# A change to a kernel

A Trainium2 kernel in Tile. Each change is traced through the code before it is run; then its result is given, and at the end why.

## The inputs

From the reference program:

~~~python
D_MODEL = 1024
BATCH = 1
SEQ = 2048
DEPTH = 2
N_EVEN = (DEPTH + 1) // 2
N_ODD = DEPTH // 2
DN_ALPHA = (2.0 * DEPTH) ** 0.25
DN_BETA = (8.0 * DEPTH) ** -0.25
RNN_WIDTH = D_MODEL // 2
RNN_HEADS = 8
RNN_HEAD_DIM = RNN_WIDTH // RNN_HEADS
CONV_WIDTH = 4
RG_C = 8.0
MLA_HEADS = 8
MLA_NOPE = 64
MLA_ROPE = 32
MLA_V = 64
MLA_Q_RANK = D_MODEL // 4
MLA_KV_RANK = D_MODEL // 8
MLA_WIDTH = MLA_HEADS * MLA_V
ROPE_THETA = 10000.0
Q_BLOCK = 128
AB_WIDTH = RNN_WIDTH + MLA_WIDTH
AB_IN = RNN_WIDTH + AB_WIDTH + MLA_Q_RANK + MLA_KV_RANK + MLA_ROPE
SSD_INNER = 2 * D_MODEL
SSD_HEAD_DIM = 64
SSD_HEADS = SSD_INNER // SSD_HEAD_DIM
SSD_GROUPS = 4
SSD_STATE = 128
SSD_CHUNK = 128
SSD_CONV_DIM = SSD_INNER + 2 * SSD_GROUPS * SSD_STATE
SSD_IN = SSD_INNER + SSD_CONV_DIM + SSD_HEADS
kernel_name = "hybrid_rglru_mla_ssd_deepnorm"
~~~

The reference program's inputs, by name, type and shape:

~~~text
x: float32 [1, 2048, 1024]
positions: int32 [1, 2048]
ab_w_in: float32 [1, 1024, 1952]
ab_conv_w: float32 [1, 4, 512]
ab_conv_b: float32 [1, 512]
ab_gate_a_w: float32 [1, 8, 64, 64]
ab_gate_a_b: float32 [1, 512]
ab_gate_x_w: float32 [1, 8, 64, 64]
ab_gate_x_b: float32 [1, 512]
ab_lambda: float32 [1, 512]
mla_q_norm: float32 [1, 256]
mla_kv_norm: float32 [1, 128]
mla_w_uq: float32 [1, 256, 768]
mla_w_ukv: float32 [1, 128, 1024]
ab_w_out: float32 [1, 1024, 1024]
ab_ln_g: float32 [1, 1024]
ab_ln_b: float32 [1, 1024]
ssd_w_in: float32 [1, 1024, 5152]
ssd_conv_w: float32 [1, 4, 3072]
ssd_conv_b: float32 [1, 3072]
ssd_dt_bias: float32 [1, 32]
ssd_a_log: float32 [1, 32]
ssd_d: float32 [1, 32]
ssd_norm: float32 [1, 2048]
ssd_w_out: float32 [1, 2048, 1024]
ssd_ln_g: float32 [1, 1024]
ssd_ln_b: float32 [1, 1024]
~~~

## The kernel

This version passes the check below. Parts that the changes do not touch are left out, as marked.

~~~python
import math
from contextlib import ExitStack
import concourse.bass as bass
import concourse.tile as tile
from concourse import mybir
F32 = mybir.dt.float32
F32R = mybir.dt.float32r
I32 = mybir.dt.int32
AF = mybir.ActivationFunctionType
ALU = mybir.AluOpType
AX = mybir.AxisListType
P = 128
# ... lines 13 to 17 left out
NT = SEQ // P
# ... lines 19 to 34 left out
class K:
# ... lines 36 to 39 left out
    def later(self, lag, fn):
        self.defer.append((self.unit + lag, fn))
# ... lines 42 to 60 left out
    def load_at(self, at, slot, src, lag=3, eng=None, rows=None):
# ... lines 62 to 67 left out
        def split():
            dst = self.W[:, slot] if isinstance(slot, int) else slot
            hi, lo = dst[:, 0:1024], dst[:, 1024:2048]
            if rows is not None:
                for k in range(2):
                    h, w = slice(512 * k, 512 * k + 512), rows[:, k:k + 1]
                    nc.scalar.activation(out=hi[:, h], in_=box[0][:, h], func=AF.Copy, scale=w)
                    nc.vector.scalar_tensor_tensor(out=lo[:, h], in0=box[0][:, h], scalar=w, in1=hi[:, h].bitcast(F32),
                                                   op0=ALU.mult, op1=ALU.subtract)
# ... lines 77 to 81 left out
            for k in range(2):
                h = slice(512 * k, 512 * k + 512)
                self.lo(eng[k], lo[:, h], box[0][:, h], hi[:, h])
        self.later(at + lag, split)
        if at:
            self.later(at, read)
# ... lines 88 to 90 left out
        return self.pp.tile([P, 512], F32, tag="ps", name="ps")
    def lo(self, eng, out, src, hi):
        eng.tensor_tensor(out=out, in0=src, in1=hi.bitcast(F32), op=ALU.subtract)
# ... lines 94 to 112 left out
    def run(self):
        nc, tc, A = self.nc, self.tc, self.A
        with ExitStack() as ctx:
            dp = ctx.enter_context(tc.tile_pool(name="dram", bufs=1, space=bass.MemoryType.DRAM))
# ... lines 117 to 128 left out
            D = self.D = {}
# ... lines 130 to 137 left out
            D["cs"] = dp.tile([NT, 32, P], F32, name="d_cs")
            D["tab"] = dp.tile([NCH, 4, P, 4, 5, 8], F32, name="d_tab")
            D["y1"] = dp.tile([NT, P, 16, P], F32, name="d_y1")
            self.pp = ctx.enter_context(tc.tile_pool(name="ps", bufs=8, space=bass.MemoryType.PSUM))
# ... lines 142 to 180 left out
    def layer0(self):
# ... lines 182 to 204 left out
        with ExitStack() as c2:
            self.at = c2.enter_context(tc.tile_pool(name="at", bufs=1))
# ... lines 207 to 209 left out
    def chunk_units(self, c, units, more, done=0):
        nxt = {}
        for u, fn in enumerate(units):
# ... lines 213 to 218 left out
            fn()
# ... lines 220 to 222 left out
    def phase_a1(self):
# ... lines 224 to 277 left out
        def pair(c, q):
# ... lines 279 to 282 left out
            def conv(j, ps):
# ... lines 284 to 288 left out
                nc.scalar.activation(out=o, in_=ps, func=AF.Identity, scale=w(3), bias=v0[:, V_CB + b:V_CB + b + 1])
# ... lines 290 to 294 left out
                def split():
# ... lines 296 to 299 left out
                self.later(2, split)
            def gates(j, hl):
                b = 2 * q + j
                for n, (k, vb) in enumerate((("r", V_BA), ("ig", V_BX))):
                    ps = self.psum()
                    self.mm3(ps, [((wab[:, b, n, 0], wab[:, b, n, 1]), (hl[:, 0], hl[:, 1]))])
                    nc.scalar.activation(out=T[k][:, j], in_=ps, func=AF.Sigmoid,
                                         bias=v0[:, vb + b:vb + b + 1])
# ... lines 308 to 311 left out
            def tail1():
                a, r, ig, xc = (T[k] for k in ("aa", "r", "ig", "xc"))
                for j in range(2):
                    b = 2 * q + j
                    nc.scalar.activation(out=a[:, j], in_=r[:, j], func=AF.Exp, scale=ca[:, b:b + 1])
                for j in range(2):
                    b = 2 * q + j
                    nc.scalar.activation(out=r[:, j], in_=r[:, j], func=AF.Tanh, scale=nca[:, b:b + 1])
# ... lines 320 to 361 left out
    def load_wc(self, s, at=1):
# ... lines 363 to 368 left out
        def split():
# ... lines 370 to 373 left out
        self.later(at + 2, split)
        self.later(at, read)
# ... lines 376 to 379 left out
        ps = self.psum()
        self.mm3(ps, [(self.wblk((2, 3, 6, 7)[b], kb), self.xk(c, kb)) for kb in range(KB)])
# ... lines 382 to 399 left out
    def phase_a2(self):
# ... lines 401 to 406 left out
        def table():
            posf = self.posf
            row = lambda i: self.cst[:, i:i + 32].rearrange("p (o n) -> p o n", o=1).to_broadcast([P, NT, 32])
            ang = p.tile([P, 512], F32, tag="cn", name="cn", bufs=4).rearrange("p (t n) -> p t n", n=32)
            k = p.tile([P, 512], F32, tag="cn", name="cn", bufs=4).rearrange("p (t n) -> p t n", n=32)
            v.tensor_tensor(out=ang, in0=posf.rearrange("p (t o) -> p t o", o=1).to_broadcast([P, NT, 32]), in1=row(C_FREQ),
# ... lines 413 to 431 left out
        def ctile(c, t):
# ... lines 433 to 438 left out
            def post():
# ... lines 440 to 445 left out
                nc.gpsimd.tensor_tensor(out=s[:, 0:2], in0=s[:, 2:4], in1=self.half[:, 0:1].to_broadcast([P, 2]), op=ALU.pow)
                def norm():
                    nc.scalar.activation(out=cn[:, 0:256], in_=ps[:, 0:256], func=AF.Copy, scale=s[:, 0:1])
                    nc.scalar.activation(out=cn[:, 256:384], in_=ps[:, 256:384], func=AF.Copy, scale=s[:, 1:2])
                    nc.scalar.copy(cn[:, 384:416], ps[:, 384:416])
                def turn():
# ... lines 452 to 456 left out
                    v.tensor_tensor(out=cn[:, 384:512].rearrange("p (a b) -> p a b", a=4),
                                    in0=kk[:, 0:1].to_broadcast([P, 4, 32]), in1=kk[:, 1:2].to_broadcast([P, 4, 32]), op=ALU.add)
                self.later(1, norm)
                self.later(3 if c else 5, turn)
# ... lines 461 to 476 left out
        for c in range(NCH):
            gs = [lambda b=b: gate(b, c) for b in range(4)] if c else []
            cs = [lambda t=t: ctile(c, t) for t in range(4)]
            self.chunk_units(c, gs + cs if c else [lambda: None] + cs, c + 1 < NCH, 0 if c else DONE)
            if c == 1:
                self.load_scaled(self.wkv[:, 0], self.wkv[:, 1], A["wkv"], v0[:, V_KN:V_KN + 1], 4)
    def load_scaled(self, dst_hi, dst_lo, src, g, lag):
# ... lines 484 to 486 left out
        def split():
# ... lines 488 to 490 left out
        self.later(lag, split)
# ... lines 492 to 533 left out
    def phase_qkv(self):
# ... lines 535 to 537 left out
        def factors(c):
# ... lines 539 to 542 left out
            for e in range(2):
                nc.scalar.activation(out=t[64 * e:64 * e + 64], in_=pt[0:64], func=AF.Copy, scale=SCALE)
        def qunit(h, c):
# ... lines 546 to 548 left out
            def post():
                qf = p.tile([P, 512], F32, tag="qf", name="qf", bufs=4)
                r, o = (slice(64, 128), slice(0, 64))[::1 - 2 * (h % 2)]
                nc.vector.tensor_tensor(out=qf[r], in0=ps[r], in1=T[c][r], op=ALU.mult)
                nc.scalar.activation(out=qf[o], in_=ps[o], func=AF.Copy, scale=SCALE)
# ... lines 554 to 570 left out
    def load_k(self, pr, kc, e):
        r = slice(64 * e, 64 * e + 64)
        self.nc.sync.dma_start(out=self.ring[r, 4 * e + kc, :].bitcast(F32),
                               in_=self.D["k"][pr, kc, r].bitcast(F32).rearrange("p s n -> p (s n)"))
    def attn_kv(self, i):
        kc, e = divmod(i, 2)
        r = slice(64 - 64 * e, 128 - 64 * e)
# ... lines 578 to 588 left out
    def phase_attn(self):
        nc, A, p, v = self.nc, self.A, self.at, self.nc.vector
# ... lines 591 to 596 left out
        half = lambda e: slice(64 * e, 64 * e + 64)
# ... lines 598 to 602 left out
        def scores(n, i):
# ... lines 604 to 611 left out
            def bank(kc):
# ... lines 613 to 622 left out
                if kc == c:
                    if c:
                        v.tensor_reduce(out=nm, in_=m[:, 0:c + 1], axis=AX.X, op=ALU.min)
                    for b in range(c + 1):
                        self.later(b + EL, lambda b=b: expo(b))
            def expo(b):
                if n not in prob:
                    while ready and ready[0][0] < n - 1:
                        trans()
                    prob[n] = prp.tile([P, 7424], F32, tag="pr", name="pr")
                ps, nw = banks[b]
                o = 512 * c * i + 64 * i * (i + 1) + 512 * b
                acc = m[:, 6 + b:7 + b] if c else ls[:, i:i + 1]
                nc.scalar.activation(out=prob[n][:, o:o + nw], in_=ps[:, 0:nw], func=AF.Exp, bias=nm, accum_out=acc)
                if b == c:
                    if i == 3:
                        ready.extend((n, kb) for kb in range(4 * c + 4))
                    self.later(1, total)
# ... lines 641 to 648 left out
        def trans():
# ... lines 650 to 660 left out
            w = slice(128 * i0, 512)
# ... lines 662 to 718 left out
        while ready or flow or any(d[1].__qualname__.endswith("expo") for d in self.defer):
# ... lines 720 to 740 left out
        ps = self.out0_ps = [self.psum(), self.psum()]
        for hf in range(2):
            self.out0_mm(ps[hf], 0, hf, 0, 4)
            self.tick()
        for hf in range(2):
            self.out0_mm(ps[hf], 0, hf, 4, 8)
# ... lines 747 to 750 left out
    def out0_split(self, tt):
# ... lines 752 to 754 left out
        for k, eng in enumerate((nc.vector, nc.gpsimd)):
            h = slice(512 * k, 512 * k + 512)
# ... lines 757 to 765 left out
    def phase_out0(self, p):
# ... lines 767 to 774 left out
        def unit(tt, half):
# ... lines 776 to 782 left out
            def post():
                x, s = xs[tt]
                self.residual(x, s, ps, half)
                if half:
                    self.later(1, lambda: scale(x, s))
            self.later(2, post)
            def scale(x, s):
                self.layernorm(x, s, gb)
                nc.sync.dma_start(out=D["x1"][tt * P:tt * P + P, :], in_=x)
                self.later(4, lambda: turn(x))
            def turn(x):
                c, t = divmod(tt, 4)
                st = []
                for hf in range(2):
                    pt = self.psum()
                    for j in range(4):
                        kb = 4 * hf + j
# ... lines 800 to 802 left out
                    f = self.xst[:, hf].rearrange("p (j n) -> p j n", j=4)
                    nc.scalar.copy(f, p3)
                    nc.scalar.copy(o[:, :, 0], p3)
                    self.lo(nc.gpsimd, o[:, :, 1], f, o[:, :, 0])
                    st.append(o)
                    nc.sync.dma_start(out=D["x1T"][c, :, 4 * hf:4 * hf + 4, t * 128:t * 128 + 128], in_=f)
                self.later(2, lambda: self.dt_tile(p, tt, st))
        self.dt_setup(p)
        load_x(0)
        for tt in range(NT):
            if tt + 1 < NT:
                load_x(tt + 1)
            if 0 < tt and tt + 1 < NT:
                self.later(1, lambda tt=tt: self.out0_split(tt + 1))
            if 0 < tt and tt + 3 < NT:
                self.later(2, lambda tt=tt: self.out0_load(tt + 3))
            if tt == NT - 2:
                self.load_xk(0, 0, 1)
                self.later(3, lambda: (self.split_xk(0, 0, 1), self.load_xk(0, 4, 5)))
            if tt == NT - 1:
                self.load_xk(0, 2, 3)
                self.later(1, lambda: (self.split_xk(0, 2, 3), self.load_xk(0, 6, 7)))
                self.later(2, lambda: self.split_xk(0, 4, 5))
            if tt in (9, 10):
                self.load_at(0, tt - 1, A["w1"][0, tt - 5])
            if tt == NT - 1:
                self.ssd_weights()
            for half in range(2):
                unit(tt, half)
                self.tick()
    def dt_setup(self, p):
        nc, A = self.nc, self.A
        self.wdt = p.tile([P, KB, 64], F32R, name="wdt", bufs=1)
        st = self.stp.tile([P, KB, 32], F32, tag="st", name="st")
        nc.sync.dma_start(out=st, in_=A["wdt"])
        nc.scalar.copy(self.wdt[:, :, 0:32], st)
        self.lo(nc.vector, self.wdt[:, :, 32:64], st, self.wdt[:, :, 0:32])
        self.dtv = p.tile([P, 2, 32], F32, name="dtv", bufs=1)
        nc.sync.dma_start(out=self.dtv, in_=A["dtv"].partition_broadcast(P))
        nc.scalar.activation(out=self.dtv[:, 1], in_=self.dtv[:, 1], func=AF.Exp)
    def dt_tile(self, p, tt, xt):
        nc = self.nc
        c, t = divmod(tt, 4)
        ps = self.psum()
        for kb in range(KB):
            for s in range(2):
                nc.tensor.matmul(ps[0:64, 0:128], self.wdt[:, kb], xt[kb // 4][:, kb % 4, s], start=(kb == 0 and s == 0),
                                 stop=(kb == KB - 1 and s == 1))
        if t == 0:
            self.dtr = p.tile([P, 4, 32], F32, tag="dr", name="dr")
        dr, d = self.dtr, p.tile([64, P], F32, tag="dq", name="dq")
        def post():
            nc.scalar.copy(d, ps[0:64, 0:128])
            self.later(2, turn)
        def turn():
            pt = self.psum()
            nc.tensor.transpose(pt[:, 0:64], d, self.ident[0:64, 0:64])
            def add():
                o = dr[:, t]
                nc.vector.tensor_tensor(out=o, in0=pt[:, 0:32], in1=self.dtv[:, 0], op=ALU.add)
                nc.vector.tensor_tensor(out=o, in0=o, in1=pt[:, 32:64], op=ALU.add)
                if t == 3:
                    self.dt_chunk(p, c, dr)
            self.later(1, add)
        self.later(1, post)
    def dt_chunk(self, p, c, dr):
        nc, D = self.nc, self.D
        z = p.tile([P, 5, 128], F32, tag="dz", name="dz", bufs=1)
        self.softplus(z, dr.rearrange("p t h -> p (t h)"))
        tab = p.tile([P, 4, 4, 5, 8], F32, tag="dtab", name="dtab", bufs=1)
        tcol = lambda i: tab[:, :, :, i].rearrange("p g t h -> p t g h")
        flat = lambda a: a.rearrange("p (t g h) -> p t g h", t=4, g=4)
        v = nc.vector
        adt, cs, dd, dt = z[:, 0], z[:, 1], z[:, 2], z[:, 4]
        v.tensor_copy(tcol(0), flat(dt))
        v.scalar_tensor_tensor(out=adt.rearrange("p (t h) -> p t h", h=32),
                               in0=dt.rearrange("p (t h) -> p t h", h=32), scalar=-1.0,
                               in1=self.dtv[:, 1:2].to_broadcast([P, 4, 32]), op0=ALU.mult, op1=ALU.mult)
        def sums():
            ps = self.psum()
            nc.tensor.matmul(ps[:, 0:128], self.cst[:, C_TRI:C_TRI + 128], adt, start=True, stop=True)
            nc.tensor.matmul(ps[:, 128:256], self.cst[:, C_ONE:C_ONE + 128], adt, start=True, stop=True)
            v.tensor_copy(cs, ps[:, 0:128])
            v.tensor_copy(tcol(1), flat(ps[:, 0:128]))
            v.tensor_tensor(out=dd, in0=ps[:, 128:256], in1=cs, op=ALU.subtract)
            nc.scalar.activation(out=tcol(4), in_=flat(ps[:, 128:256]), func=AF.Exp)
            nc.scalar.activation(out=tcol(2), in_=flat(cs), func=AF.Exp)
            nc.scalar.activation(out=dd, in_=dd, func=AF.Exp)
            v.tensor_tensor(out=tcol(3), in0=flat(dd), in1=flat(dt), op=ALU.mult)
        def turn():
            pt = self.psum()
            for t in range(4):
                nc.tensor.transpose(pt[0:32, t * 128:t * 128 + 128], cs[:, t * 32:t * 32 + 32], self.ident)
            ct = p.tile([32, 512], F32, tag="dct", name="dct", bufs=1)
            nc.scalar.copy(ct, pt[0:32])
            nc.sync.dma_start(out=D["cs"][4 * c:4 * c + 4].rearrange("t h n -> h t n"),
                              in_=ct.rearrange("h (t n) -> h t n", t=4))
            nc.sync.dma_start(out=D["tab"][c].rearrange("g p t k h -> p g (t k h)"),
                              in_=tab.rearrange("p g t k h -> p g (t k h)"))
        self.later(4, sums)
        self.later(6, turn)
    def wslot(self, s):
        return s if s < 4 else (8, 9, 4, 5, 6, 7)[s - 4]
    def ssd_weights(self):
        A = self.A
        for s, at in ((6, 1), (7, 1), (8, 4), (9, 5), (0, 7), (1, 8), (2, 10), (3, 11)):
            self.load_at(at, self.wslot(s), A["w1"][0, s])
    def xslot(self, kb):
        return self.ring[:, (2 + kb) % 8, :]
    def xstage(self, n, kb):
        if n and kb in (4, 5):
            return self.xst[:, kb - 4]
        return self.ring[:, 8 + kb // 2 % (3 if n else 2), kb % 2 * 512:kb % 2 * 512 + 512].bitcast(F32)
    def load_xk(self, n, *kbs):
        for kb in kbs:
            self.nc.sync.dma_start(out=self.xstage(n, kb), in_=self.D["x1T"][n % NCH, :, kb])
    def split_xk(self, n, *kbs):
        nc = self.nc
        for kb in kbs:
            t, st = self.xslot(kb), self.xstage(n, kb)
            nc.scalar.copy(t[:, 0:512], st)
            self.lo((nc.vector, nc.gpsimd)[kb == 3], t[:, 512:1024], st, t[:, 0:512])
    def phase_ssd(self, ctx):
        self.nring = 10
        nc, A, pc, D, v = self.nc, self.A, self.l1c, self.D, self.nc.vector
        cst = self.cst
        vec = pc.tile([P, 24, 5], F32, name="vec1")
        nc.sync.dma_start(out=vec, in_=A["vec1"])
        halo = pc.tile([P, 6, 3], F32, name="halo1")
        p = h = dsk = None
        blk = lambda g, s: (g * 4 + s - 6) if s >= 6 else (16 + g if s == 4 else 20 + g)
        N = 4 * NCH
        xslot, load_xk, split_xk = self.xslot, self.load_xk, self.split_xk
        zw = lambda kb, s: self.W[:, kb // 2, s * 1024 + (kb % 2) * 512:s * 1024 + (kb % 2) * 512 + 512]
        G, S = {}, {}
        def table(n):
            g, c = divmod(n, NCH)
            t = S[n]["tab"] = p.tile([P, 4, 5, 8], F32, tag="tab", name="tab", bufs=2)
            nc.sync.dma_start(out=t, in_=D["tab"][c, g])
        def conv(g, u, ps, o):
            b = blk(g, 6 + u if u < 4 else u)
            w = lambda k: vec[:, b, k:k + 1]
            nc.scalar.activation(out=o, in_=ps, func=AF.Identity, scale=w(3), bias=w(4))
            def taps():
                for k in range(3):
                    d = 3 - k
                    for dst, src in ((o[:, d:], ps[:, :512 - d]), (o[:, :d], halo[:, u, k:])):
                        v.scalar_tensor_tensor(out=dst, in0=src, scalar=w(k), in1=dst, op0=ALU.mult, op1=ALU.add)
                v.tensor_copy(halo[:, u], ps[:, 509:512])
                self.later(1, lambda: nc.scalar.activation(out=o, in_=o, func=AF.Silu))
            self.later(1, taps)
        def terms(n, s):
            for kb in range(KB):
                t = xslot(kb)
                x = t[:, 0:512], t[:, 512:1024]
                if s < 4:
                    yield tuple(a[:, s * 128:s * 128 + 128] for a in x), (zw(kb, 0), zw(kb, 1))
                else:
                    yield self.wblk(self.wslot(s), kb), x
        def post(n, s, ps):
            g, c = divmod(n, NCH)
            st = S[n]
            if s < 4:
                z = st["z", s] = p.tile([P, 512], F32, tag="z", name="z", bufs=6)
                nc.scalar.activation(out=z, in_=ps, func=AF.Silu)
            elif s >= 6:
                o = st["x", s - 6] = pc.tile([P, 512], F32, tag="xT", name="xT", bufs=7)
                conv(g, s - 6, ps, o)
            else:
                nm = "BC"[s - 4]
                o = st[nm] = pc.tile([P, 512], F32, tag=nm, name=nm, bufs=2)
                conv(g, s, ps, o)
        def pair(n, ss, mid=None, end=None):
            us = [(s, self.psum(), list(terms(n, s))) for s in ss]
            for hf in range(2):
                for s, ps, tm in us:
                    for k in range(4 * hf, 4 * hf + 4):
                        (ah, al), (bh, bl) = tm[k]
                        nc.tensor.matmul(ps, ah, bh, start=(k == 0), stop=False)
                        nc.tensor.matmul(ps, ah, bl, start=False, stop=False)
                        nc.tensor.matmul(ps, al, bh, start=False, stop=(k == KB - 1))
                    if hf and end and s == ss[-1]:
                        end()
                    if hf:
                        self.later(5 if n == 0 and s < 2 else 2, lambda s=s, ps=ps: post(n, s, ps))
                    self.tick()
                if mid and not hf:
                    mid()
        def bc(ap):
            return ap.rearrange("p (h n) -> p h n", h=8)
        hb = lambda a: a.rearrange("p (h o) -> p h o", o=1).to_broadcast([P, 8, 64])
        def step(n, j, t0):
            g, c = divmod(n, NCH)
            tt = 4 * c + j
            first, last = tt == 0, tt == NT - 1
            tok = slice(j * 128, j * 128 + 128)
            R = {}
            def prep():
                if j == 0:
                    table(n)
# ... lines 1003 to 1020 stand in the diff
                for u in range(4):
                    nc.tensor.transpose(px[:, u * 128:u * 128 + 128], st["x", u][:, tok], self.ident)
                pb = R["pb"] = self.psum()
                nc.tensor.transpose(pb[:, 0:128], st["B"][:, tok], self.ident)
                nc.tensor.matmul(pb[:, 128:256], st["B"][:, tok], st["C"][:, tok], start=True, stop=True)
            def spread():
                dt, cs, ecs, dd, cd = R["t"]
                px, pb = R["px"], R["pb"]
                xs = R["xs"] = p.tile([P, 512], F32, tag="xs", name="xs")
                if not last:
                    t1 = R["t1"] = p.tile([P, 512], F32, tag="t1", name="t1")
                    v.tensor_tensor(out=bc(t1), in0=bc(px), in1=hb(dd), op=ALU.mult)
                bh = R["bh"] = p.tile([P, 2, 128], F32R, tag="bh", name="bh")
                nc.scalar.copy(bh[:, 0], pb[:, 0:128])
                cbm = p.tile([P, 128], F32, tag="cbm", name="cbm")
                v.tensor_tensor(out=cbm, in0=pb[:, 128:256], in1=cst[:, C_TRI:C_TRI + 128], op=ALU.mult)
# ... lines 1037 to 1045 stand in the diff
                    self.lo(nc.gpsimd, ch[:, 1], S[n]["C"][:, tok], ch[:, 0])
                v.tensor_tensor(out=bc(xs), in0=bc(px), in1=hb(dsk[:, 8 * g:8 * g + 8]), op=ALU.mult)
            def split():
                if not last:
                    xd = R["xd"] = p.tile([P, 2, 512], F32R, tag="xd", name="xd")
                    nc.scalar.copy(xd[:, 0], R["t1"])
                    self.lo(v, xd[:, 1], R["t1"], xd[:, 0])
                    if not first:
                        nc.gpsimd.tensor_tensor(out=bc(h), in0=bc(h), in1=hb(R["t"][4]), op=ALU.mult)
            def products():
# ... lines 1056 to 1062 stand in the diff
                    hl = G["hl"]
                    po = R["po"] = self.psum()
                    self.mm3(po, [((ch[:, 0], ch[:, 1]), (hl[:, 0], hl[:, 1]))])
                if not last:
                    pst = R["pst"] = self.psum()
                    self.mm3(pst, [((bh[:, 0], bh[:, 1]), (xd[:, 0], xd[:, 1]))])
            def state():
                if first:
                    v.tensor_copy(h, R["pst"])
                elif not last:
                    v.tensor_tensor(out=h, in0=h, in1=R["pst"], op=ALU.add)
                y = R["y"] = p.tile([P, 512], F32, tag="y", name="y", bufs=2)
                if first:
                    v.tensor_tensor(out=y, in0=R["xs"], in1=R["py"], op=ALU.add)
                else:
                    v.tensor_tensor(out=bc(y), in0=bc(R["po"]), in1=hb(R["t"][2]), op=ALU.mult)
                    v.tensor_tensor(out=y, in0=y, in1=R["py"], op=ALU.add)
                    nc.gpsimd.tensor_tensor(out=y, in0=y, in1=R["xs"], op=ALU.add)
                if not last:
                    hl = G["hl"] = p.tile([P, 2, 512], F32R, tag="hl", name="hl")
                    nc.scalar.copy(hl[:, 0], h)
                    self.lo(v, hl[:, 1], h, hl[:, 0])
                nc.gpsimd.tensor_tensor(out=y, in0=y, in1=S[n]["z", j], op=ALU.mult)
# ... lines 1086 to 1092 stand in the diff
            def scale():
                nc.scalar.activation(out=R["y"], in_=R["y"], func=AF.Copy, scale=R["q"][:, 2:3])
            def back():
                y = R["y"]
                pt = R["pt"] = self.psum()
                for u in range(4):
                    nc.tensor.transpose(pt[:, u * 128:u * 128 + 128], y[:, u * 128:u * 128 + 128], self.ident)
            def store():
# ... lines 1101 to 1107 stand in the diff
            nonlocal p, h, dsk
            self.flush_of("phase_out0", "dt_")
            self.o0.close()
            p = ctx.enter_context(self.tc.tile_pool(name="l1", bufs=1))
            dsk = p.tile([P, 32], F32, name="dsk")
            nc.sync.dma_start(out=dsk, in_=A["dsk"].partition_broadcast(P))
            h = p.tile([P, 512], F32, name="h")
        def unit_order(n):
            if n == 0:
                return [4, 5, 6, 7, 8, 9, 0, 1, 2, 3]
            if n == N - 1:
                return [0, 1, 6, 7, 2, 8, 3, 4, 9, 5]
            return [4, 5, 6, 7, 8, 0, 1, 2, 3, 9] if n % NCH == 0 else [4, 5, 0, 6, 1, 7, 2, 8, 3, 9]
        split_xk(0, 6, 7)
        for n in range(N):
            g, c = divmod(n, NCH)
            S[n] = {}
            if n:
                for j in range(4):
                    step(n - 1, j, 5 + 5 * j)
            if c == NCH - 1 and g + 1 < 4:
                for s, at in ((4, 1), (5, 2), (6, 6), (7, 10), (8, 14), (0, 16), (1, 19), (2, 21), (3, 24), (9, 26)):
                    self.load_at(at, self.wslot(s), A["w1"][g + 1, s])
            if n == N - 1:
                self.out1_weights()
            if c == 0:
                self.later(4, lambda: v.memset(halo, 0.0))
            order = unit_order(n)
            for i in range(0, 10, 2):
                more, mid = n + 1 < N, None
                if i == 4:
                    if more:
                        load_xk(n + 1, 0, 1, 2, 3, 4, 5)
                    else:
                        self.out1_y(0)
                if more and i == 8:
                    mid = lambda: (split_xk(n + 1, 0, 1), load_xk(n + 1, 6, 7), split_xk(n + 1, 2, 3), open_l1() if n == 0 else None)
                if not more and i == 8:
                    mid = lambda: (self.out1_split(0), self.out1_y(1))
                pair(n, order[i:i + 2], mid, (lambda: split_xk(n + 1, 4, 5, 6, 7)) if more and i == 8 else None)
        for j in range(4):
            step(N - 1, j, 5 + SP * j)
        self.out1_first()
    def out1_weights(self):
        self.o1w = {}
        self.nw = self.core.tile([P, 16], F32, name="nw")
        self.nc.sync.dma_start(out=self.nw, in_=self.A["nw"])
        for k, (sl, at) in enumerate(((4, 5), (5, 8), (6, 9), (0, 12), (1, 13), (2, 15), (3, 16), (8, 18), (9, 19), (7, 21))):
            self.o1w[k] = self.W[:, sl]
            self.load_at(at, sl, self.A["wo1"][k], rows=self.nw[:, 2 * (k % 8):2 * (k % 8) + 2])
    def out1_y(self, i):
        if i < len(VISITS):
            self.nc.sync.dma_start(out=self.ring[:, 8:10].bitcast(F32).rearrange("p a n -> p (a n)"),
                                   in_=self.D["y1"][VISITS[i][0]].rearrange("p k n -> p (k n)"))
    def out1_split(self, i):
        nc, r = self.nc, 2 + 4 * (i % 2)
        for q in range(2):
            src, hi, lo = self.ring[:, 8 + q].bitcast(F32), self.ring[:, r + q], self.ring[:, (r + 2 + q) % 8]
            nc.scalar.copy(hi, src)
            self.lo(nc.gpsimd if q else nc.vector, lo, src, hi)
    def out1_mm(self, i, half):
        ps = self.psum()
        if half == VISITS[i][1][0] and i + 1 < len(VISITS):
            self.out1_split(i + 1)
            self.out1_y(i + 2)
        for kb in range(16):
            r = 2 + 4 * (i % 2) + kb // 8
            n0 = kb % 8 * 128
            ah, al = self.ring[:, r, n0:n0 + 128], self.ring[:, (r + 2) % 8, n0:n0 + 128]
            w = self.o1w[half * 8 + kb // 2]
            m0 = kb % 2 * 512
            bh, bl = w[:, m0:m0 + 512], w[:, 1024 + m0:1536 + m0]
            self.nc.tensor.matmul(ps, ah, bh, start=(kb == 0), stop=False)
            self.nc.tensor.matmul(ps, ah, bl, start=False, stop=False)
            self.nc.tensor.matmul(ps, al, bh, start=False, stop=(kb == 15))
            if kb % 4 == 3:
                self.tick()
        return ps
    def out1_left(self, i, pool, tag, bufs):
        nc, tt = self.nc, VISITS[i][0]
# ... lines 1188 to 1190 left out
        ps = self.out1_mm(i, 0)
# ... lines 1192 to 1198 left out
    def phase_out1(self):
        nc, A, D = self.nc, self.A, self.D
        with ExitStack() as c1:
# ... lines 1202 to 1213 left out
            def post(tt, half, ps, only):
# ... lines 1215 to 1218 left out
                if half:
                    self.later(1, lambda: scale(tt, x, s))
            def scale(tt, x, s):
# ... lines 1222 to 1225 left out
                for h in (slice(512, 1024), slice(0, 512)):
# ... lines 1227 to 1252 left out
    def layernorm(self, x, s, gb, h=slice(0, DM), eng=None):
        nc, x = self.nc, x[:, h]
        nc.vector.tensor_scalar(out=x, in0=x, scalar1=s[:, 12:13], scalar2=s[:, 15:16], op0=ALU.subtract, op1=ALU.mult)
# ... lines 1256 to 1259 left out
        for k, eng in enumerate((nc.vector, nc.gpsimd)):
            h = slice(512 * k, 512 * k + 512)
            eng.tensor_tensor(out=x[:, h], in0=x[:, h], in1=gb[:, 1, h], op=ALU.add)
    def softplus(self, z, src):
# ... lines 1264 to 1267 left out
        nc.scalar.activation(out=e, in_=t, func=AF.Exp)
# ... lines 1269 to 1349 left out
~~~

## The check

Each version is built for the chip and then run in the instruction-level simulator with its race detector on. The run must end, and the outputs must be finite and agree with the reference within bounds. A version can fail by a data race, a semaphore race, a deadlock, NaN or inf, wrong values, a read of memory that it has not written, or a refusal by the build. The simulator fills memory that was never written with NaN and refuses most reads of bytes that still belong to an earlier tile. Tile gives a tile its slot at its first write; tiles of one tag take their slots in the order in which the code first writes them, while other ready work may be reordered; a deadlock over slots is found when the kernel is built. The race detector takes semaphore waits and drains, with what follows from them, as order. Queue order serves between TensorE's matmuls and transposes, except in the row-tile case below; on another engine it does not order a compute instruction's write after an earlier compute instruction's read, whatever the distance. It also counts as data races, when nothing orders them, two engines on one PSUM bank and 32-partition quadrant, reads included; two matmuls from different row tiles of one tiling mode into one bank and quadrant; and two Pool instructions in which different Q7 cores both read or both write the same 16 partitions, the cores being counted from each operand's start partition. A wait on an engine's compute instruction covers its earlier compute instructions. Most reads of SBUF or PSUM bytes last written under another tensor's name are refused, padding included.

## Change 1, to the kernel above

~~~diff
--- before.py
+++ after.py
@@ -1003,18 +1003,13 @@
                 R["t"] = [S[n]["tab"][:, j, i] for i in range(5)]
                 e = p.tile([P, 8, 128], F32, tag="e", name="e", bufs=2)
                 nc.sync.dma_start(out=e, in_=D["cs"][tt, 8 * g:8 * g + 8].partition_broadcast(P))
-                R["e"] = [e[:, 0:4], e[:, 4:8]]
-            def decay():
+                R["e"] = e
+            def expo():
                 dt, cs, ecs, dd, cd = R["t"]
-                for hf in range(2):
-                    e = R["e"][hf]
-                    for k in range(4):
-                        hd = 4 * hf + k
-                        v.tensor_scalar(out=e[:, k], in0=e[:, k], scalar1=cs[:, hd:hd + 1], scalar2=0.0,
-                                        op0=ALU.subtract, op1=ALU.min)
-            def expo():
-                for e in R["e"]:
-                    nc.scalar.activation(out=e, in_=e, func=AF.Exp)
+                e = R["e"]
+                for hd in range(8):
+                    nc.scalar.activation(out=e[:, hd], in_=e[:, hd], func=AF.Relu, scale=-1.0, bias=cs[:, hd:hd + 1])
+                nc.scalar.activation(out=e, in_=e, func=AF.Exp, scale=-1.0)
             def turn():
                 st = S[n]
                 px = R["px"] = self.psum()
@@ -1037,9 +1032,8 @@
                 self.lo(v, bh[:, 1], pb[:, 0:128], bh[:, 0])
                 xf = R["xf"] = p.tile([P, 512], F32, tag="xf", name="xf")
                 v.tensor_tensor(out=bc(xf), in0=bc(px), in1=hb(dt), op=ALU.mult)
-                for e in R["e"]:
-                    v.tensor_tensor(out=e, in0=e, in1=cbm.rearrange("p (o n) -> p o n", o=1).to_broadcast([P, 4, 128]),
-                                    op=ALU.mult)
+                v.tensor_tensor(out=R["e"], in0=R["e"],
+                                in1=cbm.rearrange("p (o n) -> p o n", o=1).to_broadcast([P, 8, 128]), op=ALU.mult)
                 if not first:
                     ch = R["ch"] = p.tile([P, 2, 128], F32R, tag="ch", name="ch")
                     nc.scalar.copy(ch[:, 0], S[n]["C"][:, tok])
@@ -1056,7 +1050,7 @@
                 bh, ch, xd, xf, hl = (R.get(k) for k in ("bh", "ch", "xd", "xf", "hl"))
                 py = R["py"] = self.psum()
                 for k in range(8):
-                    o, e = slice(k * 64, k * 64 + 64), R["e"][k // 4][:, k % 4]
+                    o, e = slice(k * 64, k * 64 + 64), R["e"][:, k]
                     for r in (slice(0, 64), slice(64, 128)):
                         nc.tensor.matmul(py[r, o], e[:, r], xf[:, o], start=True, stop=True)
                 if not first:
@@ -1086,7 +1080,7 @@
             def norm():
                 y = R["y"]
                 q = R["q"] = p.tile([P, 4], F32, tag="q", name="q", bufs=2)
-                j2 = R["e"][0].rearrange("p k n -> p (k n)")
+                j2 = R["e"][:, 0:4].rearrange("p k n -> p (k n)")
                 nc.scalar.activation(out=j2, in_=y, func=AF.Square, accum_out=q[:, 0:1])
                 nc.gpsimd.tensor_scalar(out=q[:, 1:2], in0=q[:, 0:1], scalar1=1.0 / 512, scalar2=1e-6, op0=ALU.mult, op1=ALU.add)
                 nc.gpsimd.tensor_tensor(out=q[:, 2:3], in0=q[:, 1:2], in1=self.half[:, 0:1], op=ALU.pow)
@@ -1101,7 +1095,7 @@
                 o = p.tile([P, 512], F32, tag="yo", name="yo", bufs=2)
                 nc.scalar.copy(o, R["pt"])
                 nc.sync.dma_start(out=D["y1"][tt, :, 4 * g:4 * g + 4].rearrange("p k n -> p (k n)"), in_=o)
-            for at, fn in ((-4, prep), (-1, decay), (0, expo), (0, turn), (0, spread), (2, split), (4, products), (4, state),
+            for at, fn in ((-4, prep), (-1, expo), (0, turn), (0, spread), (2, split), (4, products), (4, state),
                            (6, norm), (8, scale), (10, back), (10, store)):
                 self.later(t0 + at, fn)
         def open_l1():
~~~

### Trace

**1. The diff, hunk by hunk.**
- Hunk 1, prep: `R["e"]` becomes the whole tile `e` [P, 8, 128], tag `e`, bufs=2, instead of two half views.
- Hunk 1, `decay`: the function is removed. It made eight Vector `tensor_scalar` calls, subtract then min.
- Hunk 1, `expo`: now eight ScalarE Relu calls over `e[:, hd]` with a bias from the `tab` tile, then one Exp over 1024 columns with scale -1.0.
- Hunk 2, spread: two Vector multiplies of [P, 4, 128] become one of [P, 8, 128].
- Hunk 3, products: the matmul's stationary operand is indexed `R["e"][:, k]`.
- Hunk 4, norm: scratch `j2` becomes `R["e"][:, 0:4]`, flattened.
- Hunk 5, schedule: (-1, decay) and (0, expo) become (-1, expo).
- No pool tag, PSUM tile, shape of a tile or DMA is altered.

**2. Is the arithmetic the same?** The old value was exp(min(e - cs, 0)), with `e[:, hd]` holding cs of target token m (column) and `cs[:, hd:hd+1]` holding cs of source token q (partition). The new first stage is Relu(-1.0 * cs_m + cs_q) = max(cs_q - cs_m, 0). The second is Exp(-1.0 * that) = exp(-max(cs_q - cs_m, 0)) = exp(min(cs_m - cs_q, 0)).
Sample: cs_q = -2 and cs_m = -5 give old min(-3, 0) = -3, new Relu(5 - 2) = 3, negated -3. With cs_q = -5 and cs_m = -2, old gives min(3, 0) = 0, new gives Relu(2 - 5) = 0, so exp is 1 both ways. That second case lies below the causal line and is masked by `C_TRI` in `cbm`. The Trainium skill's ScalarE page gives `func(scale * in + bias)` as one fused multiply-add with a single rounding. A product with -1.0 is exact, so the difference rounds just as the subtract did. The argument of Exp is never positive, which rules out overflow to inf. The values agree.

**3. Heads and shapes.** `R["t"]` is `S[n]["tab"][:, j, i]` for i = 0..4, each [P, 8]; `dt, cs, ecs, dd, cd` makes `cs` i = 1, which `tcol(1)` filled with the cumulative sum.
- hd = 0: `e[:, 0]` is [P, 128], bias column 0. The old loop had hf = 0, k = 0, also head 0.
- hd = 5: `e[:, 5]`, bias column 5. Old: hf = 1, k = 1, `e[:, 4:8][:, 1]`, the same column block.
- hd = 7: `e[:, 7]`, column 7. Old: 4 + 3.
The DMA reads `D["cs"][tt, 8 * g:8 * g + 8]`, eight heads of group g, and `tab` comes from `D["tab"][c, g]`, the same group. All eight blocks are covered before the Exp over the full tile, so each block gets exactly one Relu and one Exp.

**4. Are the new operands legal?** Input and output are SBUF F32, the bias is a [P, 1] SBUF F32 column and the scale is an immediate. The printed `AF.Sigmoid, bias=v0[:, vb + b:vb + b + 1]` has that form of bias. Relu is one of the activation functions the ScalarE page lists. An Exp over [P, 8, 128] is 1024 contiguous elements in each partition, far under the engine's 64K SBUF limit. Relu and Exp are both in the exp set, and Relu is filler in every set. The Vector multiply has both inputs in SBUF: `R["e"]` [P, 8, 128], and `cbm` split as o = 1, n = 128 and broadcast to [P, 8, 128]; the output shape matches. Both tiles start at partition 0, so no pair of inputs starts in different quadrants. Nothing here invites a refusal.

**5. Is everything written before the first read at -1?** For j = 0 and t0 = 5, prep is deferred to unit 1 and calls `table(n)`, then the DMA into `e`; expo runs at unit 4. For j = 2, t0 = 15: prep at 11, expo at 14. For j = 3, t0 = 20: prep at 16, expo at 19. `R["t"]` and `R["e"]` exist as Python names each time. The removed decay read the same two tiles at the same -1. Now ScalarE is the reader, and Tile's access history makes it wait on both DMAs. The old decay-to-expo wait between Vector and ScalarE disappears with its producer; what remains is Relu to Exp on ScalarE over the same bytes. Queue order alone would not be enough, but the context records read-after-write and write-after-read dependencies per tile and emits the required waits. No printed line opts out with a critical section.

**6. Could Exp be missed by its readers?** Spread at 0 multiplies `R["e"]` on Vector after the Exp traced at -1, and the two accesses overlap on the one tile, so a wait is placed. `products` at +4 reads `R["e"][:, k]`: k = 0 gives block 0, k = 3 gives block 3 (old `R["e"][0][:, 3]`), k = 4 gives block 4 (old `R["e"][1][:, 0]`), k = 7 gives block 7. `e[:, r]` is then [P, 64] as before. The outputs `py[r, o]` keep full-height contraction over 128 partitions, so they are two column tiles of one row tile.

**7. Slots of tag `e`.** Bufs is 2, so step j's DMA needs the slot of step j-2. With spacing 5, norm of j-2 falls at t0_j - 10 + 6 = t0_j - 4, the same unit as prep of j. Norm was deferred earlier. Does moving ScalarE work forward add a wait cycle? Expo of j at t0_j - 1 needs the DMA, which needs the Square of j-2 at t0_j - 4, which needs y from state at t0_j - 6. All of these precede expo. Across units, each n makes 5 pairs of 4 ticks, 20 ticks, equal to 4 steps of 5, so the spacing stays 5. For the final loop, `SP` is in left-out lines; even so, expo stands where decay already required the same DMA, and neither performs a first write of any tile. The order of first writes is untouched.

**8. Norm's scratch.** `R["e"][:, 0:4]` flattened is [P, 512], contiguous, the bytes of the old first half. Square writes it after the matmuls of step j have read it; the overlap is tracked by the tile. `accum_out` is unchanged.

**9. Names in the deferral queue.** phase_attn loops while some deferred function's qualified name ends in "expo". The SSD `expo` had that name before and is deferred only in phase_ssd. `flush_of("phase_out0", "dt_")` names neither it nor any step function; its body is left out. `decay` is gone from the schedule tuple as well, so no dangling name remains, and no printed line still indexes `R["e"]` as a list.

**10. Weighing.** No fault was found. The riskiest new access is ScalarE reading `cs[:, hd:hd + 1]` and rewriting `e` one unit earlier; prep at -4 with `table(n)` and the `dma_start` into `e` closes it. The sign identity through Relu and the negated Exp is exact. The remaining doubt lies in left-out lines such as `SP` and the deferral body. The forecast is that the version passes.

Verdict before the run: it passes the check (chance of passing: 95 in 100).

### Result

The version passed the check. It also gave the right result on a Trainium2 chip.

## Why change 1 passed

A near version produced NaN or inf:

~~~text
NonfiniteError: dt.float32@e_11682_set+768:[[1024, 128], [1, 128]]_acted has 506 nonfinite elements, 3.08837890625%
~~~

From that version to this one:

~~~diff
--- before.py
+++ after.py
@@ -884,5 +884,5 @@
             nc.tensor.matmul(ps[:, 128:256], self.cst[:, C_ONE:C_ONE + 128], adt, start=True, stop=True)
             v.tensor_copy(cs, ps[:, 0:128])
-            v.tensor_scalar(out=tcol(1), in0=flat(ps[:, 0:128]), scalar1=-1.0, scalar2=None, op0=ALU.mult)
+            v.tensor_copy(tcol(1), flat(ps[:, 0:128]))
             v.tensor_tensor(out=dd, in0=ps[:, 128:256], in1=cs, op=ALU.subtract)
             nc.scalar.activation(out=tcol(4), in_=flat(ps[:, 128:256]), func=AF.Exp)
@@ -1006,8 +1006,9 @@
                 R["e"] = e
             def expo():
-                dt, ncs, ecs, dd, cd = R["t"]
+                dt, cs, ecs, dd, cd = R["t"]
                 e = R["e"]
                 for hd in range(8):
-                    nc.scalar.activation(out=e[:, hd], in_=e[:, hd], func=AF.Exp, bias=ncs[:, hd:hd + 1])
+                    nc.scalar.activation(out=e[:, hd], in_=e[:, hd], func=AF.Relu, scale=-1.0, bias=cs[:, hd:hd + 1])
+                nc.scalar.activation(out=e, in_=e, func=AF.Exp, scale=-1.0)
             def turn():
                 st = S[n]
@@ -1019,5 +1020,5 @@
                 nc.tensor.matmul(pb[:, 128:256], st["B"][:, tok], st["C"][:, tok], start=True, stop=True)
             def spread():
-                dt, ncs, ecs, dd, cd = R["t"]
+                dt, cs, ecs, dd, cd = R["t"]
                 px, pb = R["px"], R["pb"]
                 xs = R["xs"] = p.tile([P, 512], F32, tag="xs", name="xs")
@@ -1032,7 +1033,6 @@
                 xf = R["xf"] = p.tile([P, 512], F32, tag="xf", name="xf")
                 v.tensor_tensor(out=bc(xf), in0=bc(px), in1=hb(dt), op=ALU.mult)
-                v.scalar_tensor_tensor(out=R["e"], in0=R["e"], scalar=1.0,
-                                       in1=cbm.rearrange("p (o n) -> p o n", o=1).to_broadcast([P, 8, 128]),
-                                       op0=ALU.min, op1=ALU.mult)
+                v.tensor_tensor(out=R["e"], in0=R["e"],
+                                in1=cbm.rearrange("p (o n) -> p o n", o=1).to_broadcast([P, 8, 128]), op=ALU.mult)
                 if not first:
                     ch = R["ch"] = p.tile([P, 2, 128], F32R, tag="ch", name="ch")
~~~

The easiest place to break is the exponential on the non-causal side, where source `q` is later than target `m`. There `cs_m - cs_q` is positive and can be large. The code decides the case: `func=AF.Relu, scale=-1.0, bias=cs[:, hd:hd + 1]` forms max(cs_q - cs_m, 0), and `func=AF.Exp, scale=-1.0` then sees an argument of at most 0, so every result lies in [0, 1] before the `cbm` multiply.

The near version ran `func=AF.Exp, bias=ncs[:, hd:hd + 1]`, with `ncs` the negated sums, on the unclamped difference. It clamped only afterwards, by `op0=ALU.min` with scalar 1.0 in `spread`. The message names an `e` tile at offset 768 with a [128, 128] pattern and the suffix `_acted`: 768 is 6 × 128, so head 6. The count of 506 out of 16384 is 3.088 percent. The check stopped on the activation result, likely the Exp output itself, before the min could help. By the code, min(inf, 1) would be 1, so whether that version gives a right result on a chip is open (not run).

The changed order of readers is safe too: the DMA into `e`, `table(n)`, the eight Relu calls, the Exp and the multiply share tracked tiles, and Tile emits the waits.

The trace in hindsight. Step 2 decided it: it derived max(cs_q - cs_m, 0), worked both signs, and stated that "The argument of Exp is never positive", which is exactly what the near version lacked. Recounted: prep, expo and norm units, 5 pairs of 4 ticks as 20, heads 0, 5 and 7, and blocks 3 and 4 all stand. Step 7 (`SP`) and step 9 (the body of `flush_of`) touched left-out lines and said so; step 2 also takes the mask in `C_TRI` from its use, since its contents are not printed. The result settles the doubts in step 10 about `SP` and the deferral body for this version.

To carry over. When a clamp around an exponential is moved or rewritten, check that it still bounds the argument before the Exp, masked-out elements included, because the check rejects a nonfinite intermediate even where a later min would remove it.
